# RMSNorm with three resident SBUF slots: regrouping the output stores of the first two tiles and issuing part of them from the ScalarE DMA queue

A Trainium2 kernel in Tile, reviewed for correctness before it was run.

## The reference

~~~python
import numpy as np
def setup_inputs():
    batch, seq, dim = 16, 1024, 512
    return {
        "x": np.random.randn(batch, seq, dim).astype(np.float32),
        "gamma": np.ones(dim, dtype=np.float32),
    }
def reference(x: np.ndarray, gamma: np.ndarray) -> np.ndarray:
    eps = 1e-5
    rms = np.sqrt(np.mean(x ** 2, axis=-1, keepdims=True) + eps)
    return (x / rms * gamma).astype(np.float32)
import numpy as _np_drawn
_drawn = setup_inputs
def setup_inputs():
    _np_drawn.random.seed(118808517)
    return _drawn()
~~~

## The kernel before

This version passed the check below.

~~~python
from contextlib import ExitStack
import concourse.bass as bass
import concourse.tile as tile
from concourse import bass_utils, mybir
from concourse._compat import with_exitstack
@with_exitstack
def kernel_body(
    ctx: ExitStack,
    tc: tile.TileContext,
    x: bass.AP,
    gamma: bass.AP,
    out: bass.AP,
):
    nc = tc.nc
    P = nc.NUM_PARTITIONS
    eps = 1e-5
    fp32 = mybir.dt.float32
    AF = mybir.ActivationFunctionType
    OP = mybir.AluOpType
    xf = x.flatten_outer_dims()
    of = out.flatten_outer_dims()
    N, D = xf.shape
    R = 32
    assert N == 4 * P * R
    xv = xf.rearrange("(t p r) d -> t p r d", p=P, r=R)
    ov = of.rearrange("(t p r) d -> t p r d", p=P, r=R)
    ctx.enter_context(tc.manual_schedule())
    nc.scalar.addr_align(128, offset=0, max_nops=0)
    const = ctx.enter_context(tc.tile_pool(name="const", bufs=1))
    stats = ctx.enter_context(tc.tile_pool(name="stats", bufs=9))
    psum = ctx.enter_context(tc.tile_pool(name="psum", bufs=1, space=bass.MemoryType.PSUM))
    slots = [const.tile([P, R, D], fp32, name=f"slot{i}") for i in range(3)]
    before_scale = []
    def load(t, slot, r0, r1):
        dma = nc.sync.dma_start(out=slots[slot][:, r0:r1], in_=xv[t][:, r0:r1])
        before_scale.append((slot, r0, r1, dma))
    def store(t, slot, r0, r1):
        dma = nc.sync.dma_start(out=ov[t][:, r0:r1], in_=slots[slot][:, r0:r1])
        before_scale.append((slot, r0, r1, dma))
    gamma_row = const.tile([1, D], fp32)
    pieces = (0, 128, 224, 320, 416, D)
    load(0, 0, 0, 1)
    load(0, 0, 1, 8)
    for c0, c1 in zip(pieces, pieces[1:]):
        nc.sync.dma_start(out=gamma_row[:, c0:c1], in_=gamma.unsqueeze(0)[:, c0:c1])
    load(0, 0, 8, 16)
    load(0, 0, 16, 32)
    load(1, 1, 0, 16)
    ones_col = const.tile([1, P], fp32)
    nc.gpsimd.memset(ones_col, 1.0)
    gamma_psum = psum.tile([P, 1, D], fp32, name="gamma_psum")
    nc.tensor.matmul(gamma_psum[:, 0], ones_col, gamma_row, start=True, stop=True)
    gamma_b = const.tile([P, 1, D], fp32)
    eps_t = const.tile([P, 1], fp32)
    nc.gpsimd.memset(eps_t, eps)
    table = const.tile([P, 1], fp32)
    nc.scalar.activation(out=table, in_=eps_t, func=AF.Sqrt)
    groups = [
        (0, 0, 7, (7,), 3),
        (0, 7, 9, (9,), 5),
        (0, 16, 16, (7, 9), 7),
        (1, 0, 16, (7, 9), 7),
        (1, 16, 16, (7, 5, 4), 7),
        (2, 0, 16, (7, 5, 4), 7),
        (2, 16, 16, (7, 5, 4), 7),
        (3, 0, 16, (7, 5, 4), 7),
        (3, 16, 16, (7, 5, 4), 3),
    ]
    slot_of = [0, 1, 2, 0]
    def square_sums(ss, t, g, r, m, k):
        if m == 9:
            sq = slots[2][:, 23:32, :]
        else:
            home, name, most = ((psum, "sq_psum", 7), (const, "sq_sbuf", 5))[k % 2]
            sq = home.tile([P, most, D], fp32, name=name)
        rows = slots[slot_of[t]][:, g + r : g + r + m, :]
        nc.scalar.activation(out=sq[:, :m], in_=rows, func=AF.Square)
        nc.vector.tensor_reduce(
            out=ss[:, r : r + m, 0], in_=sq[:, :m], axis=mybir.AxisListType.X, op=OP.add
        )
    def inverse_rms(ss, n):
        nc.scalar.activation(out=ss[:, :n, 0], in_=ss[:, :n, 0], func=AF.Sqrt, bias=eps_t, scale=1.0 / D)
        nc.vector.reciprocal(out=ss[:, :n, 0], in_=ss[:, :n, 0])
        return ss
    def scale_by_pool(rstd, t, g, n, share):
        part = slots[slot_of[t]][:, g + n - share : g + n, :]
        by_row = rstd[:, n - share : n].to_broadcast([P, share, D])
        nc.gpsimd.tensor_tensor(out=part, in0=part, in1=by_row, op=OP.mult)
        last = nc.gpsimd.tensor_tensor(
            out=part, in0=part, in1=gamma_b.to_broadcast([P, share, D]), op=OP.mult
        )
        before_scale.append((slot_of[t], g + n - share, g + n, last))
    def scale(rstd, t, g, r0, r1):
        x = slots[slot_of[t]]
        for r in range(r0, r1):
            nc.scalar.activation(out=x[:, g + r, :], in_=x[:, g + r, :], func=AF.Copy, scale=rstd[:, r])
    def times_gamma(t, g, r0, r1):
        part = slots[slot_of[t]][:, g + r0 : g + r1, :]
        scaled = nc.vector.tensor_tensor(
            out=part, in0=part, in1=gamma_psum.to_broadcast([P, r1 - r0, D]), op=OP.mult
        )
        for slot, b0, b1, earlier in before_scale:
            if slot == slot_of[t] and b0 < g + r1 and g + r0 < b1:
                tc.declare_no_dep(scaled.ins, earlier.ins, reason="ScalarE waited for it before it scaled these rows")
    def transfers(t, g):
        if (t, g) == (0, 0):
            store(0, 0, 0, 1)
            load(1, 1, 16, 32)
            store(0, 0, 1, 2)
            load(2, 2, 0, 23)
        elif (t, g) == (0, 16):
            store(0, 0, 2, 3)
            load(2, 2, 23, 32)
            store(0, 0, 3, 16)
            store(0, 0, 16, 32)
            load(3, 0, 0, 16)
            load(3, 0, 16, 32)
        elif (t, g) == (1, 16):
            store(1, 1, 0, 32)
        elif (t, g) == (2, 16):
            store(2, 2, 0, 32)
        elif (t, g) == (3, 0):
            store(3, 0, 0, 16)
        elif (t, g) == (3, 16):
            store(3, 0, 16, 32)
    def pieces_of(group):
        t, g, n, pieces, share = group
        ss = stats.tile([P, 16, 1], fp32, name="ss")
        r = 0
        todo = []
        for k, m in enumerate(pieces):
            todo.append((ss, t, g, r, m, k))
            r += m
        return ss, todo
    ss, todo = pieces_of(groups[0])
    for piece in todo:
        square_sums(*piece)
    rstd = inverse_rms(ss, groups[0][2])
    nc.scalar.copy(out=gamma_b[:, 0], in_=gamma_psum[:, 0])
    for k, group in enumerate(groups):
        t, g, n, pieces, share = group
        mine = n - share
        half = (mine + 1) // 2
        ahead = groups[k + 1 :][:1]
        ss, todo = pieces_of(ahead[0]) if ahead else (None, [])
        scale_by_pool(rstd, t, g, n, share)
        for piece in todo[:2]:
            square_sums(*piece)
        scale(rstd, t, g, 0, half)
        for piece in todo[2:]:
            square_sums(*piece)
        scale(rstd, t, g, half, mine)
        times_gamma(t, g, 0, mine)
        transfers(t, g)
        for nxt in ahead:
            rstd = inverse_rms(ss, nxt[2])
_INS = ['x', 'gamma']
_OUTS = [((16, 1024, 512), 'float32')]
def kernel(**inputs):
    import numpy as _np
    import concourse.bacc as _bacc
    import concourse.tile as _tile
    from concourse import mybir as _mybir
    from concourse.bass_utils import run_bass_kernel_spmd as _run
    nc = _bacc.Bacc("TRN2", target_bir_lowering=False, num_devices=1)
    arrays, args = {}, []
    for name in _INS:
        a = _np.ascontiguousarray(inputs[name])
        if a.dtype.kind in "iu":
            a = a.astype(_np.int64)
        arrays[f"in_{name}_dram"] = a
        args.append(nc.dram_tensor(f"in_{name}_dram", a.shape, _mybir.dt.from_np(a.dtype), kind="ExternalInput").ap())
    for i, (shape, dtype) in enumerate(_OUTS):
        dt = _mybir.dt.from_np(_np.dtype(dtype))
        args.append(nc.dram_tensor(f"out_{i}_dram", shape, dt, kind="ExternalOutput").ap())
    with _tile.TileContext(nc) as tc:
        kernel_body(tc, *args)
    r = _run(nc, [arrays], core_ids=[0])
    got = tuple(r.results[0][f"out_{i}_dram"] for i in range(len(_OUTS)))
    return got[0]
~~~

## The change

The kernel normalises four tiles of `[128, 32, 512]` through three SBUF slots, with ScalarE, VectorE and GpSimd sharing the scaling. The change gives `store` a `queue` parameter, holds back rows 2 to 5 of tile 0 and rows 0 to 3 of tile 1, and sends those two pieces from `nc.scalar` during later groups. This shortens the run of transfers on the sync queue, so that loads and the large stores start earlier, while ScalarE's queue carries the small remainders.

~~~diff
--- before.py
+++ after.py
@@ -33,10 +33,10 @@
     before_scale = []
     def load(t, slot, r0, r1):
         dma = nc.sync.dma_start(out=slots[slot][:, r0:r1], in_=xv[t][:, r0:r1])
         before_scale.append((slot, r0, r1, dma))
-    def store(t, slot, r0, r1):
-        dma = nc.sync.dma_start(out=ov[t][:, r0:r1], in_=slots[slot][:, r0:r1])
+    def store(t, slot, r0, r1, queue=nc.sync):
+        dma = queue.dma_start(out=ov[t][:, r0:r1], in_=slots[slot][:, r0:r1])
         before_scale.append((slot, r0, r1, dma))
     gamma_row = const.tile([1, D], fp32)
     pieces = (0, 128, 224, 320, 416, D)
     load(0, 0, 0, 1)
@@ -108,16 +108,15 @@
             load(1, 1, 16, 32)
             store(0, 0, 1, 2)
             load(2, 2, 0, 23)
         elif (t, g) == (0, 16):
-            store(0, 0, 2, 3)
             load(2, 2, 23, 32)
-            store(0, 0, 3, 16)
+            store(0, 0, 6, 16)
             store(0, 0, 16, 32)
             load(3, 0, 0, 16)
             load(3, 0, 16, 32)
         elif (t, g) == (1, 16):
-            store(1, 1, 0, 32)
+            store(1, 1, 4, 32)
         elif (t, g) == (2, 16):
             store(2, 2, 0, 32)
         elif (t, g) == (3, 0):
             store(3, 0, 0, 16)
@@ -146,11 +145,15 @@
         scale_by_pool(rstd, t, g, n, share)
         for piece in todo[:2]:
             square_sums(*piece)
         scale(rstd, t, g, 0, half)
+        if (t, g) == (1, 0):
+            store(0, 0, 2, 6, nc.scalar)
         for piece in todo[2:]:
             square_sums(*piece)
         scale(rstd, t, g, half, mine)
+        if (t, g) == (2, 0):
+            store(1, 1, 0, 4, nc.scalar)
         times_gamma(t, g, 0, mine)
         transfers(t, g)
         for nxt in ahead:
             rstd = inverse_rms(ss, nxt[2])
~~~

## The check

The check is the build for the chip, then a run in the instruction-level simulator with its race detector on. The run must end, and the outputs must be finite and agree with the reference within bounds. The ways it can end:

A. it passes
B. a data race: two accesses to the same memory (SBUF, PSUM or DRAM) that nothing orders, a PSUM bank conflict among them
C. a semaphore race: a wait that different increments can meet, or an increment or clear that is not ordered with a wait and can change what the wait sees
D. deadlock or hang: instructions wait on each other for ever, whether the build finds the cycle, the simulator stops, or the run times out
E. NaN or inf turns up in an output or on the way
F. wrong values: finite, but they differ from the reference by more than the check allows
G. a read of memory that was never written or still holds another tile's data, or an access out of bounds
H. the build refuses the kernel: no space, an operand or instruction that the hardware rules do not allow, or a check of the builder such as low-precision accumulation
I. the chip stops the program with an error

## The review, before the run

**Slot 0, rows 2 to 5 (least trust).** `slot_of = [0, 1, 2, 0]`, so tiles 0 and 3 share slot 0. The order in which the code issues accesses to these rows is:

- k=0, group (0,0): ScalarE and VectorE finish rows 0 to 3, and GpSimd finishes rows 4 to 6 (n=7, share=3). `transfers` stores only rows 0 and 1.
- k=2, group (0,16): `transfers` issues `load(2, 2, 23, 32)`, `store(0, 0, 6, 16)`, `store(0, 0, 16, 32)`, then `load(3, 0, 0, 16)` and `load(3, 0, 16, 32)`.
- k=3, group (1,0): `store(0, 0, 2, 6, nc.scalar)`.

The deferred store therefore follows the reload of the same rows. Before the change, `store(0, 0, 2, 3)` and `store(0, 0, 3, 16)` both stood ahead of `load(3, 0, 0, 16)`.

Tile derives dependencies from program order. `load(3, 0, 0, 16)` waits for the last writers of rows 2 to 5, and no read by a store stands in its way. The later store gets a read-after-write wait on that load, so the accesses are ordered, but the wrong way round for the data.

The first write of tile 3's scaling comes at k=7, so at k=3 the rows hold raw `x` of tile 3. The store sends those to `ov[0][:, 2:6]`. Tile 0's normalised rows 2 to 5 are overwritten before anything copies them out.

That is 128 × 4 = 512 of 16384 output rows, about 3.1 %. Each holds unrelated standard normal values in place of the expected ones. Errors of order 1 cannot fit any reasonable bound. All values are finite.

**Slot 1, rows 0 to 3.** `store(1, 1, 4, 32)` is issued at k=4 and `store(1, 1, 0, 4, nc.scalar)` at k=5. No later load uses slot 1, and rows 0 to 3 were final after `times_gamma(1, 0, ...)` at k=3. This one is safe.

**Output coverage.** Tile 0 is written as 0:1, 1:2, 2:6, 6:16 and 16:32. Tile 1 is written as 4:32 and 0:4. Every row is written once and no DRAM ranges overlap.

**`declare_no_dep`.** At k=7, `times_gamma(3, 0, 0, 9)` drops its edge to the scalar-queue store of rows 2 to 5. ScalarE's in-place `scale` of those rows comes first and has the write-after-read wait on that store. VectorE waits for `scale`, so the order still holds through ScalarE. GpSimd's part of (3,0) is rows 9 to 15, which the new store does not touch. No race follows from the stale data.

**Deadlock.** At k=3 ScalarE's stream waits for `load(3, 0, 0, 16)`. That load sits on sync behind `store(0, 0, 16, 32)`. This store needs `times_gamma(0, 16, ...)` and GpSimd's share, which depend only on ScalarE work issued at k=2 or before. `load(2, 2, 23, 32)` needs the nine-row square scratch in slot 2 released, which happened while preparing group 1. There is no cycle, only a stall.

**Semaphores.** Both new stores are plain fp32 copies. The Trainium skill's page on DMA lists ACT as an HWDGE issuer, and Tile generates the waits across queues. No explicit counts are written here.

**Space and PSUM.** Three slots take 192 KiB per partition. With `gamma_row`, `gamma_b`, the 10 KiB `sq_sbuf` and small tiles this is unchanged from the version that passed. PSUM is still one bank for gamma and seven for squares.

**Uninitialised reads and numerics.** Every byte the new stores read has been written. The Sqrt, reciprocal and multiply path is untouched.

Chances: A 2 %, B 3 %, C 1 %, D 2 %, E 0.5 %, F 90 %, G 0.5 %, H 0.5 %, I 0.5 %.

Forecast: F

## The result

The version gave wrong values.

~~~text
output 0 (16, 1024, 512): relative error 2.497e-01 (under 2e-2 is asked for); farthest at (1, 450, 121): -3.6401913166046143 for 3.650258779525757
~~~

## The repair

A later version passed the same check. Against the failing version:

~~~diff
--- before.py
+++ after.py
@@ -104,14 +104,12 @@
                 tc.declare_no_dep(scaled.ins, earlier.ins, reason="ScalarE waited for it before it scaled these rows")
     def transfers(t, g):
         if (t, g) == (0, 0):
-            store(0, 0, 0, 1)
             load(1, 1, 16, 32)
-            store(0, 0, 1, 2)
             load(2, 2, 0, 23)
         elif (t, g) == (0, 16):
-            load(2, 2, 23, 32)
             store(0, 0, 6, 16)
             store(0, 0, 16, 32)
+            load(2, 2, 23, 32)
             load(3, 0, 0, 16)
             load(3, 0, 16, 32)
         elif (t, g) == (1, 16):
@@ -145,13 +143,15 @@
         scale_by_pool(rstd, t, g, n, share)
         for piece in todo[:2]:
             square_sums(*piece)
+        if (t, g) == (0, 7):
+            store(0, 0, 0, 2, nc.scalar)
         scale(rstd, t, g, 0, half)
-        if (t, g) == (1, 0):
-            store(0, 0, 2, 6, nc.scalar)
         for piece in todo[2:]:
             square_sums(*piece)
         scale(rstd, t, g, half, mine)
-        if (t, g) == (2, 0):
+        if (t, g) == (0, 16):
+            store(0, 0, 2, 6, nc.scalar)
+        elif (t, g) == (2, 0):
             store(1, 1, 0, 4, nc.scalar)
         times_gamma(t, g, 0, mine)
         transfers(t, g)
~~~

## Which parts matter

Each of these was run through the same check:

- only the part of the repair at lines 107 to 115 (from `store(0, 0, 0, 1)`) of the failing version: produced NaN or inf ("output 0 (16, 1024, 512): relative error nan (under 2e-2 is asked for); farthest at (0, 0, 0): nan for -0.8055127263069153; 131072 of 8388608 elements are not finite")
- only the part of the repair at lines 148 to 150 (from `scale(rstd, t, g, 0, half)`) of the failing version: produced NaN or inf ("output 0 (16, 1024, 512): relative error nan (under 2e-2 is asked for); farthest at (0, 2, 0): nan for -0.9577125310897827; 262144 of 8388608 elements are not finite")
- only the part of the repair at lines 154 to 154 (from `if (t, g) == (2, 0):`) of the failing version: gave wrong values, as before
- the repair without its part at lines 107 to 115 (from `store(0, 0, 0, 1)`) of the failing version: passed the check
- the repair without its part at lines 148 to 150 (from `scale(rstd, t, g, 0, half)`) of the failing version: produced NaN or inf ("output 0 (16, 1024, 512): relative error nan (under 2e-2 is asked for); farthest at (0, 0, 0): nan for -0.8055127263069153; 131072 of 8388608 elements are not finite")
- the repair without its part at lines 154 to 154 (from `if (t, g) == (2, 0):`) of the failing version: produced NaN or inf ("output 0 (16, 1024, 512): relative error nan (under 2e-2 is asked for); farthest at (0, 2, 0): nan for -0.9577125310897827; 262144 of 8388608 elements are not finite")

## Why

**The fault.** Tiles 0 and 3 share slot 0, because `slot_of = [0, 1, 2, 0]`. Counting `groups` from k=0, (0,0) is k=0, (0,16) is k=2, (1,0) is k=3 and (3,0) is k=7.

- k=0 finishes rows 0 to 6 of tile 0 in place. `transfers` stores only rows 0 and 1.
- At the end of k=2, `transfers` issues `store(0, 0, 6, 16)`, `store(0, 0, 16, 32)` and then `load(3, 0, 0, 16)`, which overwrites rows 0 to 15 of slot 0.
- k=3 issues `store(0, 0, 2, 6, nc.scalar)`, which reads rows 2 to 5 of that slot.

The only store of those rows therefore follows their reload in program order. Tile takes dependencies from that order, so the store waits for the load. The accesses are ordered, so there is no race to report. In-place scaling of tile 3 starts at k=7, so by the code the store sends raw `x` of tile 3 to `ov[0][:, 2:6]`.

**The message.** Output (1, 450, 121) is flat row 1 × 1024 + 450 = 1474. With 32 rows per partition, that is tile 0, partition 46, row 2, inside the range 2 to 5. The stale rows number 128 × 4 = 512 of 16384. An unrelated unit-variance value gives a squared error of about 2. If the relative error is a ratio of norms, that is sqrt(2 × 512 / 16384) = 0.25, against 2.497e-01 reported.

**The repair.** Two changes cure it:

- lines 148 to 150 delete the store at (1, 0);
- line 154 issues `store(0, 0, 2, 6, nc.scalar)` at (0, 16), before that trip's `transfers`, so `load(3, 0, 0, 16)` now comes after the read.

This cures the fault and does not merely silence the check: the store now comes before the reload of its rows. The part runs agree.

- Line 154 alone still gave wrong values. Rows 2 to 5 are stored correctly, and the surviving store at (1, 0) then writes over them.
- Lines 148 to 150 alone left rows 2 to 5 unstored: 128 × 4 × 512 = 262144 non-finite elements, starting at (0, 2, 0). The repair without line 154 gave the same count.
- The repair without lines 107 to 115 passed.

Lines 107 to 115 are therefore not needed. They remove the sync stores of rows 0 and 1 and move `load(2, 2, 23, 32)` behind two stores. Removing those stores makes `store(0, 0, 0, 2, nc.scalar)` at (0, 7), inside lines 148 to 150, necessary. Without it, 128 × 2 × 512 = 131072 elements are not finite, as two runs show.

The smallest repair the evidence suggests is to move the one store from (1, 0) to (0, 16) and leave the sync stores of rows 0 and 1 alone (not run).

**Not settled.** No run prints the stored rows. That they are raw `x` of tile 3, and not its scaled form, follows from the code only. The run without lines 148 to 150 still has the late store, but its message reports only the non-finite elements.

## On a chip

Yes: the same wrong rows would be expected on a chip, without an error, because the program itself places the store after the reload and every wait is honoured. This rests on the code; the Trainium skill's page on DMA says a full completion count means the load's data has landed, so a store that waits for it would read tile 3's rows. No chip run is shown.

## The review in hindsight

The review forecast F and named the cause. The deciding step was to list, trip by trip, the accesses to rows 2 to 5 of slot 0 and to compare the place of the deferred store with `load(3, 0, 0, 16)`: "The deferred store therefore follows the reload of the same rows." It then separated ordering from data ("ordered, but the wrong way round for the data"), which spoke against B (it kept 3 %). Its count of 512 rows in 16384 agrees with the reported relative error, and the tool's farthest element lies in row 2 of tile 0.

One side remark is loose. It says that the nine-row scratch in slot 2 was released "while preparing group 1". Pieces of 9 rows also occur for (0,16) and (1,0), and the last is squared during trip k=2, ahead of that trip's `transfers`, which issues `load(2, 2, 23, 32)`. The conclusion that there is no cycle still holds.

## What to carry to other kernels

When a store is deferred or moved to another queue, list every later load into the same buffer and check that the store still precedes it in program order. Where no edge has been declared away, automatic dependency tracking orders the accesses as they are written, so a store placed after the reload runs without a race report and sends the wrong tile. After splitting stores, also check that every output row is stored: in the part runs the missing rows appeared in the simulator as non-finite elements in exactly the count of the missing range.
